# A change to a kernel

A Trainium2 kernel in Tile. Each change is traced through the code before it is run; then its result is given, and at the end why.

## The inputs

From the reference program:

~~~python
D_MODEL = 1024
BATCH = 1
SEQ = 256
DEPTH = 1
CHUNK = 64
HEAD_DIM = 64
N_BRANCH = 4
BRANCH_WIDTH = D_MODEL // N_BRANCH
CONV_WIDTH = 3
SC_WIDTH = BRANCH_WIDTH
SB_HEADS = BRANCH_WIDTH // HEAD_DIM
SB_WIDTH = SB_HEADS * HEAD_DIM
SB_BLOCK = 128
RW_HEADS = BRANCH_WIDTH // HEAD_DIM
RW_WIDTH = RW_HEADS * HEAD_DIM
RW_DECAY_LORA = 64
RW_A_LORA = 64
RW_GATE_LORA = 128
RW_GN_EPS = 64e-5
RW_DECAY_SCALE = math.exp(-0.5)
SG_GROUPS = 4
SG_WIDTH = BRANCH_WIDTH
SG_GROUP_WIDTH = SG_WIDTH // SG_GROUPS
SG_CHUNK = 128
D_FF = ((8 * D_MODEL // 3 + 127) // 128) * 128
RMS_EPS = 1e-6
LN_EPS = 1e-5
SC_OFF = 0
SB_OFF = SC_OFF + 3 * SC_WIDTH
RW_OFF = SB_OFF + 3 * SB_WIDTH
RW_COLS = 3 * RW_WIDTH + RW_DECAY_LORA + RW_A_LORA + RW_GATE_LORA
SG_OFF = RW_OFF + RW_COLS
GATE_OFF = SG_OFF + 2 * SG_WIDTH
IN_COLS = GATE_OFF + N_BRANCH * D_MODEL
DEPTH_2 = 2
N_A = DEPTH_2 // 2
N_B = DEPTH_2 - N_A
MIX_WIDTH = D_MODEL
MEM_LEN = 256
MEM_HEADS = 4
SWA_KV_HEADS = 4
EPS = 1e-6
def setup_inputs(seed=0):
    out = dict(first_inputs(seed))
    for name, value in second_inputs(seed + 1).items():
        if name != "x":
            out[name + "_2"] = value
    return out
def setup_inputs(seed=0):
    import zlib
    import numpy as np
    out = dict(_drawn_inputs(seed))
    spreads = {}
    factors = {'gate_b': 3.319,
     'rw_w2': 3.731,
     'rw_a0': 6.818,
     'rw_k_k': 8.0,
     'rw_k_a': 6.116,
     'rw_gn_g': 6.726,
     'rw_gn_b': 8.0,
     'sg_ln_g': 8.0,
     'sg_ln_b': 29.939,
     'sg_b': 5.686,
     'norm_mix_2': 4.231,
     'pool_scale_2': 4.195,
     'kv_norm_2': 8.0,
     'k_norm_2': 21.74,
     'q_norm_2': 22.258,
     'mem_norm_2': 8.0,
     'mem_q_norm_2': 8.0,
     'mem_k_norm_2': 8.0,
     'sinks_2': 64.0,
     'norm_mlp_2': 5.162}
    for name, (base, spread) in spreads.items():
        noise = np.random.default_rng([zlib.crc32(name.encode()), seed]).standard_normal(out[name].shape)
        drawn = base * np.exp(spread * noise) if base else spread * noise
        out[name] = jnp.asarray(drawn.astype(out[name].dtype))
    for name, factor in factors.items():
        out[name] = (out[name] * factor).astype(out[name].dtype)
    return out
~~~

## The kernel

This version passes the check below. Parts that the changes do not touch are left out, as marked.

~~~python
import math
from contextlib import ExitStack
import numpy as np
import concourse.bass as bass
from concourse import mybir
F32 = mybir.dt.float32
F32R = mybir.dt.float32r
I32 = mybir.dt.int32
AF = mybir.ActivationFunctionType
ALU = mybir.AluOpType
AX = mybir.AxisListType
P = 128
T = 256
D = 1024
KT = D // P
NFF = 2816 // P
NFF2 = 4096 // P
CH = 64
RMS_EPS = 1e-6
LN_EPS = 1e-5
GN_EPS = 64e-5
DECAY = math.exp(-0.5)
BIG = 1e30
LEVELS = (2, 4, 8, 16, 32)
WINDOWS = (2, 4, 8, 16)
POOL_BLOCKS = ((0, 0), (1, 0), (0, 1), (1, 1), (2, 1), (1, 2), (2, 2))
SWA_PAIRS = ((0, 3), (1, 4), (2, 5), (6, 9), (7, 10), (8, 11))
SLOPES = [2.0 ** (-8.0 * (h + 1) / 12.0) for h in range(12)]
def _constants():
# ... lines 30 to 37 left out
    mix = [
# ... lines 39 to 42 left out
        ("chunk", np.tile((np.arange(T) % CH != 0) * 1.0, (P, 1))),
# ... lines 44 to 63 left out
    tt = np.arange(P)
# ... lines 65 to 70 left out
def _pack(parts, dtype):
    offs, cols, at = {}, [], 0
    for name, a in parts:
        a = np.ascontiguousarray(a, dtype=dtype)
        offs[name] = (at, at + a.shape[1])
        at += a.shape[1]
        cols.append(a)
    return offs, np.ascontiguousarray(np.concatenate(cols, axis=1))
COFF, CARR, CDT = {}, {}, {}
# ... lines 80 to 82 left out
PARAM_COLS = [
# ... lines 84 to 93 left out
NPV = _at
def build(tc, I, out):
# ... lines 96 to 98 left out
        def __init__(self, engine):
            self.engine = engine
        def __getattr__(self, name):
            f = getattr(self.engine, name)
            def call(*a, **k):
                ins = f(*a, **k)
                if stepping[0] and hasattr(ins, "ins"):
                    tc.keep_in_program_order(ins)
                return ins
            return call
    V, S, G, TE = nc.vector, nc.scalar, nc.gpsimd, Pinned(nc.tensor)
    ctx = ExitStack()
    def pool(name, psum=False):
        kw = {"space": bass.MemoryType.PSUM} if psum else {}
        return tc.tile_pool(name=name, bufs=1, **kw)
    uid = [0]
    hp = [30]
    def nm(base):
        uid[0] += 1
        return f"{base}_{uid[0]}"
# ... lines 119 to 123 left out
    def psum_mm():
        return ps.tile([P, 512], F32, name=nm("mm"), tag="mm", bufs=3)
    def psum(f):
        tag, n = {"M": ("sa", 3), "A": ("sa", 3), "B": ("sb", 2)}[f]
        return ps.tile([P, 512], F32, name=nm("ps"), tag=tag, bufs=n)
    def t8():
        return ap8.tile([P, KT, T], F32, name=nm("a8"), tag="a8", bufs=4)
    def tok8():
        return ap8.tile([P, 2, D], F32, name=nm("a8"), tag="a8", bufs=4)
    class Pair:
        def __init__(self, h, l):
            self.h, self.l = h, l
        def __getitem__(self, i):
            return Pair(self.h[i], self.l[i])
    def pair(make):
        return Pair(make(), make())
    def pair8(p=None, tag="a8", bufs=4):
        return pair(lambda: (p or ap8).tile([P, KT, T], F32R, name=nm(tag), tag=tag, bufs=bufs))
    def scr(shape, name, f="M", bufs=None):
        small = shape[-1] < 64
        tag = name if bufs else ("t" if small else "s") + f
        n = bufs or (16 if small else {"M": 6, "A": 6, "B": 4}[f])
        return sp.tile(shape, F32, name=nm(name), tag=tag, bufs=n)
    def load_split(src, kt, n=256, tag="w", bufs=4, size=1024):
        raw = wp.tile([P, size], F32, name=nm("raw"), tag=tag + "raw", bufs=bufs)
        wh = wp.tile([P, size], F32R, name=nm("wh"), tag=tag + "h", bufs=bufs)
        wl = wp.tile([P, size], F32R, name=nm("wl"), tag=tag + "l", bufs=bufs)
        m = kt * n
        nc.sync.dma_start(out=raw[:, :m].rearrange("p (k n) -> p k n", n=n), in_=src)
        with tc.high_priority(offset=hp[0]):
            S.copy(wh[:, :m], raw[:, :m])
            V.tensor_tensor(out=wl[:, :m], in0=raw[:, :m], in1=wh[:, :m].bitcast(F32), op=ALU.subtract)
        return Pair(*(z[:, :m].rearrange("p (k n) -> p k n", n=n) for z in (wh, wl)))
    def mm3(o, a, b, first, last):
        TE.matmul(o, a.h, b.h, start=first, stop=False)
        TE.matmul(o, a.h, b.l, start=False, stop=False)
        TE.matmul(o, a.l, b.h, start=False, stop=last)
    def late(ins):
        tc.keep_in_program_order(ins)
    def urgent():
        return tc.high_priority(offset=40)
    def ft(x, k):
        return x[k] if isinstance(x, list) else x[:, k]
    side = []
    def tick():
        stepping[0] = True
        for entry in list(side):
            entry[2] += entry[1]
            while entry[2] >= 1 and entry in side:
                entry[2] -= 1
                if next(entry[0], entry) is entry:
                    side.remove(entry)
        stepping[0] = False
    def beside(g, wait=0, rate=0.5):
        entry = [g, rate, 1 - rate * (1 + wait)]
        side.append(entry)
        return entry
    def finish(*entries):
        for entry in entries or list(side):
            if entry in side:
                side.remove(entry)
                for _ in entry[0]:
                    pass
    def both(gs, wait=0):
        for i, g in enumerate(gs):
            beside(g, wait + i)
    def fm_block(src, x, kt=KT, pre=None, bank=psum_mm, first_half=None):
        o = [bank()[:, :T] for _ in range(2)]
        n = 2 if pre else 4
        for a in range(0, kt, n):
            b = min(a + n, kt)
            w = pre[a // n] if pre else load_split(src[:, a:b], b - a)
            if a and first_half:
                finish(first_half)
            for j in range(2):
                c = slice(j * P, j * P + P)
                for k in range(a, b):
                    mm3(o[j], w[:, k - a, c], ft(x, k), k == 0, k == kt - 1)
                tick()
        return o
    def tm_block(src, x):
        o = [psum_mm()[:, :T] for _ in range(2)]
        for a in range(0, KT, 4):
            w = load_split(src[:, a : a + 4], 4)
            for j in range(2):
                c = slice(j * P, j * P + P)
                for k in range(a, a + 4):
                    mm3(o[j], ft(x, k)[:, c], w[:, k - a], k == 0, k == KT - 1)
                tick()
        return o
    def wide_block(src, x, kt):
        o = [psum_mm() for _ in range(2)]
        for a in range(0, kt, 2):
            w = load_split(src[:, a : a + 2], 2, 512)
            for j in range(2):
                c = slice(j * P, j * P + P)
                for k in range(a, a + 2):
                    mm3(o[j], ft(x, k)[:, c], w[:, k - a], k == 0, k == kt - 1)
                tick()
        return o
    def features(h, ks, use, f="M"):
        for k0 in ks[::2]:
            o = psum(f)
            for i in range(4):
                k, j = k0 + i // 2, i % 2
                TE.transpose(o[:, i * P : i * P + P], h[:, j, k * P : k * P + P], ident)
            for k in (k0, k0 + 1):
                use(k, o[:, (k - k0) * T : (k - k0) * T + T])
            yield
    def split(x, src):
        S.copy(x.h, src)
        V.tensor_tensor(out=x.l, in0=src, in1=x.h.bitcast(F32), op=ALU.subtract)
    def split_scaled(x, src, g):
        S.mul(x.h, src, g)
        V.scalar_tensor_tensor(out=x.l, in0=src, scalar=g, in1=x.h.bitcast(F32), op0=ALU.mult, op1=ALU.subtract)
    def stt(o, a, sc, b, op0=ALU.mult, op1=ALU.add):
        return V.scalar_tensor_tensor(out=o, in0=a, scalar=sc, in1=b, op0=op0, op1=op1)
    def tt(o, a, b, op=ALU.mult):
        return V.tensor_tensor(out=o, in0=a, in1=b, op=op)
    def ts(o, a, s1, s2=None, op0=ALU.mult, op1=None):
        if s2 is None:
            V.tensor_scalar(out=o, in0=a, scalar1=s1, scalar2=None, op0=op0)
        else:
            return V.tensor_scalar(out=o, in0=a, scalar1=s1, scalar2=s2, op0=op0, op1=op1)
    def squares(x, f="M", pin=False):
        acc = scr([P, T], "ssa", f)
        for k in range(KT):
            sq = acc if k == 0 else scr([P, T], "ssq", f)
            i = S.activation(out=sq, in_=ft(x, k), func=AF.Square)
            if k:
                tt(acc, acc, sq, ALU.add)
            elif pin:
                late(i)
        return acc
    def token_sums(o, acc):
        for j in range(2):
            TE.matmul(o[:, j : j + 1], acc[:, j * P : j * P + P], ones[:, 0:1], start=True, stop=True)
        return o
    def power(r, z=None):
        G.tensor_tensor(out=r, in0=r if z is None else z, in1=mhalf[:, : r.shape[-1]], op=ALU.pow)
    def mean_sq(sqs, f="M", dst=None):
        r = scr([P, 2], "msq", f) if dst is None else dst
        ts(r, token_sums(psum(f)[:, 0:2], sqs), 1.0 / D, RMS_EPS, ALU.mult, ALU.add)
        return r
    class TokenSums:
        def __init__(self, name):
            self.ss = cp.tile([P, 2, 2], F32, name=nm("ss" + name), tag="ss", bufs=3)
        def add(self, z, j, cb):
            sq = scr([P, 512], "sqw", bufs=1)
            S.activation(out=sq, in_=z, func=AF.Square, accum_out=self.ss[:, j, cb : cb + 1])
        def mean(self, dst=None):
            r = scr([P, 2], "msq") if dst is None else dst
            tt(r, self.ss[:, :, 0], self.ss[:, :, 1], ALU.add)
            ts(r, r, 1.0 / D, RMS_EPS, ALU.mult, ALU.add)
            return r
    def spread(r, f="M"):
        o = psum(f)[:, :T]
        for j in range(2):
            TE.matmul(o[:, j * P : j * P + P], r[:, j : j + 1].to_broadcast([P, P]), ident, start=True, stop=True)
        return o
    def spread_sb(r, dst=None, f="M"):
        s = scr([P, T], "rstd", bufs=1) if dst is None else dst
        S.copy(s, spread(r, f))
        return s
    def head_sums(sq, f, o=None, at=0):
        o = psum(f) if o is None else o
        for j in range(2):
            TE.matmul(o[:, at + 2 * j : at + 2 * j + 2], sq[:, j * P : j * P + P], bones[:, 0:P:64],
                      start=True, stop=True)
        return o
    def widen_heads(tmp, r):
        late(V.tensor_copy(tmp, r.rearrange("p (k o) -> p k o", o=1).to_broadcast([P, r.shape[-1], 64])))
    def spread_heads(tmp, n, f):
        o = psum(f)[:, : n * P]
        for j in range(2):
            for k in range(n // 2):
                i = j * n + 2 * k
                TE.matmul(o[:, k * T + j * P : k * T + j * P + P], flat(tmp[:, i : i + 2]), ident,
                          start=True, stop=True)
        return o
    def together(*parts):
        parts = list(parts)
        while parts:
            parts = [g for g in parts if next(g, parts) is not parts]
            yield
    def load_const(p, key):
        t = p.tile([P, CARR[key].shape[1]], CDT[key], name=nm(key), tag=key)
        nc.sync.dma_start(out=t, in_=I[key])
        return lambda name: t[:, COFF[key][name][0] : COFF[key][name][1]]
    def flat(z):
        return z.rearrange("p a b -> p (a b)")
    def over(z, n):
        return z.rearrange("p (o k) -> p o k", o=1).to_broadcast([P, n, z.shape[-1]])
    pv = cp.tile([P, NPV], F32, name="pv")
    nc.sync.dma_start(out=pv, in_=I["pv"])
    FIRST = ((0, 1), (1, 2), (2, 4), (4, 6), (6, 8))
    xT = t8()
    for a, b in FIRST:
        nc.scalar.dma_start(out=xT[:, a:b], in_=I["xT"][:, a:b])
    def pvec(name, a=0, b=None):
        lo, hi = PV[name]
        return pv[:, lo + a : hi if b is None else lo + b]
    S.preload_act_table(AF.Sigmoid)
    mhalf = cp.tile([P, 8], F32, name="mhalf")
    G.memset(mhalf, -0.5)
    cold = scr([P, T], "cold")
    V.memset(cold, 0.0)
    o = psum_mm()[:, :T]
    for _ in range(7):
        TE.matmul(o, cold[:, :P], cold, start=True, stop=True)
    ph1 = ExitStack()
    m1 = ph1.enter_context(pool("m1"))
    def mt(shape, name, dt=F32, tag=None, bufs=1):
        return m1.tile(shape, dt, name=nm(name), tag=tag or name, bufs=bufs)
    def q2(name, f, dt=F32, shape=(P, 2, T)):
        return m1.tile(list(shape), dt, name=nm(name), tag="q" + f, bufs={"A": 16, "B": 10}[f])
    xp = pair8()
    z_first = {b: psum("M") for b in (3, 1)}
    for a, b in FIRST:
        for k in range(a, b):
            split_scaled(xp[:, k], xT[:, k], pvec("mix_norm_g", k, k + 1))
        for z, o in z_first.items():
            w = load_split(I["w_in"][6 + z][:, a:b], b - a)
            for j in range(2):
                for k in range(a, b):
                    mm3(o[:, j * T : j * T + T], w[:, k - a, j * P : j * P + P], xp[:, k], k + j == 0, k + j == KT)
    CB = load_const(cp, "cb")
    ident, bones, ones = CB("ident"), CB("bones"), CB("ones")
    rtok, rs = cp.tile([P, 2], F32, name="rtok"), scr([P, T], "rstd", bufs=1)
    def input_norm():
        sqs = squares(xT, pin=True)
        yield
        yield
        yield
        power(rtok, mean_sq(sqs, "B"))
        yield
        spread_sb(rtok, rs, "B")
    beside(input_norm(), 0, 1.0)
    omu = mt([P, 8], "omu")
    ts(omu, pvec("rw_mu"), -1.0, 1.0, ALU.mult, ALU.add)
    oka = mt([P, 2], "oka")
    ts(oka, pvec("rw_k_a"), -1.0, 1.0, ALU.mult, ALU.add)
    zq = [None] * 4
    def shifted(b, o):
        zq[b] = q2("zl", "A")
        for j in range(2):
            n = 2 * b + j
            z = scr([P, T], "zr")
            with urgent():
                tt(z, o[j], rs)
            S.mul(zq[b][:, j], z, omu[:, n : n + 1])
            stt(zq[b][:, j, 1:], z[:, : T - 1], pvec("rw_mu", n, n + 1), zq[b][:, j, 1:])
    for b in (0, 2):
        o = fm_block(I["w_in"][6 + b], xp)
        if b == 0:
            finish()
            for z in (3, 1):
                shifted(z, [z_first[z][:, j * T : j * T + T] for j in range(2)])
            wlo = q2("wlo", "A")
            nc.sync.dma_start(out=wlo, in_=I["lora"])
            CM = load_const(m1, "cm")
            CI = load_const(m1, "ci")
        shifted(b, o)
    r2, k2_, v2, xx = zq
    yh = {}
    def y_pair(name, f):
        yh[name] = pair(lambda: q2("y" + name, f, F32R))
        return yh[name]
    def rwkv():
        sig, av, gv = q2("sig", "A"), q2("av", "A"), q2("gv", "A")
        sgx = scr([P, T], "sgx", "A")
        S.activation(out=sgx, in_=xx[:, 1], func=AF.Sigmoid)
        th = scr([P, T], "th", "A")
        S.activation(out=th[0:64], in_=xx[0:64, 0], func=AF.Tanh)
        yield
        ow, oa, og_ = psum("A"), psum("A"), psum("A")
        for j in range(2):
            c = slice(j * P, j * P + P)
            jt = slice(j * T, j * T + T)
            TE.matmul(ow[:, jt], wlo[0:64, 0, c], th[0:64], start=True, stop=True)
            TE.matmul(oa[:, jt], wlo[64:128, 0, c], xx[64:128, 0], start=True, stop=True)
            TE.matmul(og_[:, jt], wlo[:, 1, c], sgx, start=True, stop=True)
        for j in range(2):
            jt = slice(j * T, j * T + T)
            S.activation(out=sig[:, j], in_=ow[:, jt], func=AF.Sigmoid, bias=pvec("rw_w0", j, j + 1))
            S.activation(out=av[:, j], in_=oa[:, jt], func=AF.Sigmoid, bias=pvec("rw_a0", j, j + 1))
        S.copy(flat(gv), og_)
        yield
        sraw, scum = q2("sraw", "A", shape=(P, 8, CH)), q2("scum", "A", shape=(P, 8, CH))
        for j in range(2):
            V.tensor_tensor_scan(out=flat(sraw[:, 4 * j : 4 * j + 4]), data0=CM("chunk"), data1=sig[:, j],
# ... lines 415 to 420 left out
        kkr, sq = q2("kkr", "A"), q2("sq", "A")
        for j in range(2):
            S.mul(kkr[:, j], k2_[:, j], pvec("rw_k_k", j, j + 1))
        S.activation(out=sq, in_=kkr, func=AF.Square)
# ... lines 425 to 435 left out
        S.activation(out=ex, in_=ex, func=AF.Exp, scale=-DECAY)
        S.activation(out=flat(epos), in_=flat(scum), func=AF.Exp, scale=DECAY)
        S.activation(out=eneg, in_=scum, func=AF.Exp, scale=-DECAY)
        S.activation(out=gfac[:, 0:7], in_=gfac[:, 0:7], func=AF.Exp, scale=-DECAY)
# ... lines 440 to 464 left out
        for b in range(2):
# ... lines 466 to 476 left out
            X, Y, PX = (q2(n, "A", shape=(P, 4, P)) for n in ("X", "Y", "PX"))
# ... lines 478 to 494 left out
            def half(z, w):
                return z.rearrange("p (n w m) -> p n w m", w=2, m=m)[:, :, w]
            def half4(z, w):
                return z.rearrange("p h (n w m) -> p h n w m", w=2, m=m)[:, :, :, w]
            def packed(o):
                return o[:, :256].rearrange("p (h n m) -> p h n m", h=4, m=m)
            def lmask(name):
                return CI(name).rearrange("p (o n m) -> p o n m", o=1, m=m).to_broadcast([P, 4, nb, m])
            def level(b, lhs, rhs, w):
                o = psum("A")
                for h in range(4):
                    TE.matmul(o[:, 64 * h : 64 * h + 64], lhs[:, h], half(rhs[:, h], w), start=True, stop=True)
                return packed(o)
# ... lines 508 to 585 left out
        gnb, sq = q2("gnb", "A"), q2("sq", "A")
# ... lines 587 to 593 left out
        S.activation(out=sq, in_=yt, func=AF.Square)
# ... lines 595 to 623 left out
    def gated_output(name, br, first=False):
        b = yh[name]
        for cb in range(2):
# ... lines 627 to 643 left out
            tick()
    def scaled_keys(dst, z, gain, f):
        sq = scr([P, T], "ssq", f)
        S.activation(out=sq, in_=z, func=AF.Square)
        S.mul(dst, z, gain)
        return sq
    def head_factor(r, sums, m, f):
        two = lambda y: y.rearrange("p (o a) -> p o a", o=2)
        stt(two(r), m.rearrange("p (a o) -> p a o", o=1).to_broadcast([P, 2, 2]), 64.0 * RMS_EPS, two(sums))
        power(r)
    def normed_keys(dst, sq, f, m):
        yield
        r = scr([P, 4], "rk4", f)
        head_factor(r, head_sums(sq, f)[:, 0:4], m, f)
        yield
        wide = scr([P, 4, 64], "rkx", f)
        widen_heads(wide, r)
        yield
        tt(dst, dst, spread_heads(wide, 2, f))
    mem_gain = cp.tile([P, 2], F32, name="mem_gain")
    stt(mem_gain, pvec("mem_k_norm_2"), 8.0, pvec("mem_q_norm_2"), ALU.mult, ALU.mult)
    swa_gain = cp.tile([P, 1], F32, name="swa_gain")
    stt(swa_gain, pvec("k_norm_2"), 8.0, pvec("q_norm_2"), ALU.mult, ALU.mult)
    mkv = [(cp.tile([P, 2, T], F32, name=f"mk{l}"), cp.tile([P, 2, 256], F32, name=f"mv{l}")) for l in range(2)]
    mmem, rmem = cp.tile([P, 2], F32, name="mmem"), cp.tile([P, 2], F32, name="rmem")
    hm = []
    memT = t8()
    def memory_norm():
        nc.sync.dma_start(out=memT, in_=I["memT"])
        for _ in range(6):
            yield
        sqs = squares(memT, "B")
        for _ in range(6):
            yield
        power(rmem, mean_sq(sqs, "B", mmem))
        yield
    def memory(l):
        if l == 0:
            t = [mt([P, 4, T], "mem", F32R, "at", 4) for _ in range(4)]
            hm.append([Pair(*(t[2 * i + k // 4][:, k % 4] for i in range(2))) for k in range(KT)])
        else:
            t = [q2("mem", "A", F32R) for _ in range(8)]
            hm.append([Pair(*(t[4 * i + k // 2][:, k % 2] for i in range(2))) for k in range(KT)])
        for k in range(KT):
            split_scaled(hm[l][k], memT[:, k], pvec("mem_norm_2", 8 * l + k, 8 * l + k + 1))
            yield
    def memory_keys(l):
        o = fm_block(I["w_mkv"][l, 0], hm[l])
        return [scaled_keys(mkv[l][0][:, j], o[j], mem_gain[:, l : l + 1], "B") for j in range(2)]
    def memory_keys_norm(l, sqs):
        return together(*(normed_keys(mkv[l][0][:, j], sqs[j], "B", mmem) for j in range(2)))
    def memory_values(l):
        o = tm_block(I["w_mkv"][l, 1], hm[l])
        for j in range(2):
            S.mul(mkv[l][1][:, j], o[j], rmem[:, j : j + 1])
    rw = beside(rwkv(), 0, 0.6)
    bsb, csb, cx, ac = (q2(n, "B") for n in ("bsb", "csb", "cx", "ac"))
    for dst, blk in ((bsb, 0), (csb, 1), (cx, 2)):
        o = fm_block(I["w_in"][blk], xp)
        with urgent():
            for j in range(2):
                tt(dst[:, j], o[j], rs)
    tt(cx, cx, csb)
    for j in range(2):
        S.mul(ac[:, j], cx[:, j], pvec("sc_conv_w", 4 + j, 5 + j))
        stt(ac[:, j, 1:], cx[:, j, : T - 1], pvec("sc_conv_w", 2 + j, 3 + j), ac[:, j, 1:])
        stt(ac[:, j, 2:], cx[:, j, : T - 2], pvec("sc_conv_w", j, j + 1), ac[:, j, 2:])
    tt(ac, ac, bsb)
    split(y_pair("sc", "B"), ac)
    sgb = mt([P, 2, P], "sgb")
    nc.sync.dma_start(out=sgb, in_=I["sgb"])
    wm, lngb = q2("sgw", "B", shape=(P, 4, P)), q2("lngb", "B")
    nc.sync.dma_start(out=wm, in_=I["sgw"])
    nc.sync.dma_start(out=lngb, in_=I["lngb"])
    tt(wm, wm, over(CM("tril"), 4))
    ug, vg = q2("ug", "B"), q2("vg", "B")
    o = fm_block(I["w_in"][10], xp)
    with urgent():
        for j in range(2):
            tt(ug[:, j], o[j], rs)
    S.activation(out=ug, in_=ug, func=AF.Gelu_apprx_tanh)
    o = tm_block(I["w_in"][11], xp)
    for j in range(2):
        S.activation(out=vg[:, j], in_=o[j], func=AF.Gelu_apprx_tanh, scale=rtok[:, j : j + 1])
    def spatial():
        y = y_pair("sg", "B")
        mvs = []
        for n in range(2):
            bst = scr([P, 6], "bst", "B")
            V.bn_stats(out=bst, in_=vg[:, n])
            mv = scr([P, 2], "mv", "B")
            V.bn_aggr(out=mv, in_=bst)
            ts(mv[:, 1:2], mv[:, 1:2], LN_EPS, op0=ALU.add)
            power(mv[:, 1:2])
            mvs.append(mv)
        yield
        for n, mv in enumerate(mvs):
            late(ts(vg[:, n], vg[:, n], mv[:, 0:1], mv[:, 1:2], ALU.subtract, ALU.mult))
            tt(vg[:, n], vg[:, n], lngb[:, 0])
            tt(vg[:, n], vg[:, n], lngb[:, 1], ALU.add)
        for n in range(2):
            yield
            o = psum("B")
            for g in range(4):
                TE.matmul(o[64 * (g % 2) : 64 * (g % 2) + 64, (g // 2) * P : (g // 2) * P + P],
                          vg[:, n, 64 * g : 64 * g + 64], wm[:, g], start=True, stop=True)
            nt = slice(n * P, n * P + P)
            mx = scr([P, 2, P], "mx", "B")
            tt(mx, o[:, :T].rearrange("p (j t) -> p j t", j=2), sgb, ALU.add)
            tt(mx, mx, ug[:, :, nt])
            split(y[:, :, nt], mx)
    sg = beside(spatial(), 0, 1.0)
    zero = mt([P, 1], "zero")
    G.memset(zero, 0.0)
    qbd = [q2("qbd", "B") for _ in range(2)]
    for z in qbd:
        G.memset(z, 0.0)
    o = fm_block(I["w_in"][3], xp)
    with urgent():
        for j in range(2):
            tt(qbd[j][0:64, 0], o[j][0:64], rs[0:64])
            tt(qbd[j][64:128, 1], o[j][64:128], rs[64:128])
    finish(sg)
    kT_ = q2("kT", "B")
    o = fm_block(I["w_in"][4], xp)
    with urgent():
        for j in range(2):
            tt(kT_[:, j], o[j], rs)
    vtm = q2("vtm", "B")
    o = tm_block(I["w_in"][5], xp)
    with urgent():
        for j in range(2):
            S.mul(vtm[:, j], o[j], rtok[:, j : j + 1])
    def sb_weights(o, nh, nk):
        beta, keep, incl = (q2(n, "B", shape=(P, 512)) for n in ("beta", "keep", "incl"))
        S.activation(out=beta, in_=o, func=AF.Sigmoid, scale=0.125)
        S.activation(out=keep, in_=o, func=AF.Sigmoid, scale=-0.125)
        b3, k3 = (z.rearrange("p (h k) -> p h k", h=nh)[:, :, nk - P :] for z in (beta, keep))
        tt(b3, b3, over(CM("sbm"), nh))
        tt(k3, k3, over(CM("sbi"), nh), ALU.max)
        for h in range(nh):
            hk = slice(h * nk, h * nk + nk)
            V.tensor_tensor_scan(out=incl[:, hk][:, ::-1], data0=keep[:, hk][:, ::-1], data1=zero.to_broadcast([P, nk]),
                                 initial=1.0, op0=ALU.mult, op1=ALU.add)
        tt(beta[:, :511], beta[:, :511], incl[:, 1:])
        return beta
    def sb_transposed(w):
        o = psum("B")
        for i in range(4):
            TE.transpose(o[:, i * P : i * P + P], w[:, i * P : i * P + P], ident)
        wT = q2("wT", "B", shape=(P, 512))
        S.copy(wT, o)
        return wT
    def stick_breaking():
        o = psum("B")
        for j in range(2):
            for h in range(2):
                TE.matmul(o[:, (2 * j + h) * P : (2 * j + h + 1) * P], qbd[j][:, h, :P], kT_[:, j, :P],
                          start=True, stop=True)
        w = sb_weights(o, 4, P)
# ... lines 804 to 838 left out
    def memories():
        yield from memory(0)
        yield from memory(1)
# ... lines 842 to 859 left out
    memory_values(0)
    r = sums.mean()
    power(r)
    ksq = memory_keys(1)
    finish()
    xn = tok8()
    for j in range(2):
        late(S.mul(xn[:, j], x2[:, j], r[:, j : j + 1]))
    xp = pair8()
    def normalised_features():
        yield from features(xn, range(KT), lambda k, z: split_scaled(xp[:, k], z, pvec("ffn_norm_g", k, k + 1)))
    nf = beside(normalised_features(), 0, 1.0)
    memory_values(1)
    finish(nf)
    beside(memory_keys_norm(1, ksq))
    ph1.close()
    phb = ExitStack()
    bp = phb.enter_context(pool("bp"))
    bands = bp.tile([P, 4, 2 * T], F32R, name="bands")
    ph2 = ExitStack()
    fp = ph2.enter_context(pool("fp"))
    ff = pair(lambda: fp.tile([P, NFF, T], F32R, name=nm("ff")))
    def conv3(o, n):
        a = scr([P, T], "cv", "A")
        tap = lambda i: pvec("ffn_conv_w", 44 * i + n, 44 * i + n + 1)
        S.mul(a, o, tap(2))
        stt(a[:, 1:], o[:, : T - 1], tap(1), a[:, 1:])
        stt(a[:, 2:], o[:, : T - 2], tap(0), a[:, 2:])
        return a
    for n in range(NFF):
        o = fm_block(I["w_up"][n], xp)
        ga, va = conv3(o[0], n), conv3(o[1], NFF + n)
        S.activation(out=ga, in_=ga, func=AF.Silu)
        tt(va, va, ga)
        split(ff[:, n], va)
        if n in (4, 8):
            i = n // 4 - 1
            raw = bp.tile([P, 4, 256], F32, name=nm("raw"), tag="raw")
            nc.sync.dma_start(out=raw, in_=I["bands"][:, i])
            for a in range(2):
                S.copy(bands[:, 2 * i + a], flat(raw[:, 2 * a : 2 * a + 2]))
    gf = pvec("final_norm_g")
    gm = cp.tile([P, KT], F32, name="gm")
    tt(gm, gf, pvec("norm_mix_2", 0, 8))
    gp = pair8()
    x3, y3 = tok8(), x2
    gfb = fp.tile([P, D], F32, name="gfb")
    nc.sync.dma_start(out=gfb, in_=I["gfb"])
    sums3, sumsy = TokenSums("x3"), TokenSums("y3")
    gm_split = lambda k, z: split_scaled(gp[:, k], z, gm[:, k : k + 1])
    for cb in range(2):
        o = wide_block(I["w_dn"][cb], ff, NFF)
        c = slice(512 * cb, 512 * cb + 512)
        for j in range(2):
            with urgent():
                tt(x3[:, j, c], o[j], x2[:, j, c], ALU.add)
        tf = beside(features(x3, range(4 * cb, 4 * cb + 4), gm_split), 1, 1.0)
        for j in range(2):
            sums3.add(x3[:, j, c], j, cb)
# ... lines 919 to 921 left out
    def final_norms():
        r1, r2, m2 = (cp.tile([P, 2], F32, name=n) for n in ("r1", "r2", "m2"))
        sums3.mean(r1)
        ts(r2, r1, RMS_EPS)
        tt(m2, sumsy.ss[:, :, 0], sumsy.ss[:, :, 1], ALU.add)
        stt(m2, m2, 1.0 / D, r2)
        power(r1)
        power(r2, m2)
        return r1, r2, m2
    def q_heads(p, z, f, bufs=2):
        qb = p.tile([P, T], F32, name=nm("qb"), tag="qb" + f, bufs=bufs)
        sq = p.tile([P, T], F32, name=nm("qsq"), tag="qsq" + f, bufs=bufs)
        S.activation(out=sq, in_=z, func=AF.Square)
        S.copy(qb, z)
        return qb, sq
    def attend(p, f, dst, q, m, kT, vt, vh, swa=None):
        qb, sq = q
# ... lines 939 to 946 left out
        sc = p.tile([P, 2, 2 * T], F32, name=nm("sc"), tag="sc" + f)
# ... lines 948 to 987 left out
        for a in range(2):
            o = psum(f)
            pieces = [(s, tb) for s in range(2) for tb in range(2) if (s + 1) * P <= nks[tb]]
            for i, (s, tb) in enumerate(pieces):
                TE.transpose(o[:, i * P : i * P + P], sc[:, a, tb * T + s * P : tb * T + s * P + P], ident)
            n = len(pieces) * P
            pT = p.tile([P, 512], F32, name=nm("pT"), tag="pT" + f, bufs=2)
# ... lines 995 to 1001 left out
        for s in range(2):
            n = T if s == 0 or swa is None else P
            for a in range(2):
                TE.matmul(o[hs[a], T - n :], vt[:, s, vh[a] * 64 : vh[a] * 64 + 64], pTs[a][:, s * T : s * T + n],
                          start=(s == 0), stop=(s == 1))
        split(dst, o)
    def mem_attention(p, l, qs, m, y):
        return [attend(p, "AB"[j], y[:, 6 + j], qs[j], m, mkv[l][0][:, j], mkv[l][1], (2 * j, 2 * j + 1)) for j in range(2)]
    def mlp(h, hp_, sums, l, use, tf):
        ph = ExitStack()
        p = ph.enter_context(pool(nm("mlp")))
        u = pair(lambda: p.tile([P, NFF2, T], F32R, name=nm("u")))
        rs2 = p.tile([P, 2], F32, name=nm("rs2"), tag="rs2")
        V.reciprocal(rs2, sums.mean())
        for nb in range(NFF2 // 2):
            o = fm_block(I["w_up2"][l, nb], hp_, first_half=None if nb else tf)
            for j in range(2):
                n = 2 * nb + j
                r = scr([P, T], "rl", "A")
                S.activation(out=r, in_=o[j], func=AF.Relu)
                sq = scr([P, T], "rq", "A")
                tt(sq, r, r)
                split(u[:, n], sq)
        hn = tok8()
        tf = None
        for cb in range(2):
            o = wide_block(I["w_dn2"][l, cb], u, NFF2)
            c = slice(512 * cb, 512 * cb + 512)
            for j in range(2):
                with urgent():
                    stt(hn[:, j, c], o[j], rs2[:, j : j + 1], h[:, j, c])
            tf = use(hn, cb)
        ph.close()
        return hn, tf
    def out_half(l, a, y, h, hn, done=None):
        tf = None
        for cb in range(2):
            o = wide_block(I["w_out2"][l, cb, :, a : a + 4], [y[:, a + k] for k in range(4)], 4)
            c = slice(512 * cb, 512 * cb + 512)
            for j in range(2):
                with urgent():
                    tt(hn[:, j, c], o[j], h(j, c), ALU.add)
            if done:
                tf = done(hn, cb)
        return tf
    def to_mlp(l):
        sums, g = TokenSums("h"), pair8()
        use = lambda k, z: split_scaled(g[:, k], z, pvec("norm_mlp_2", 8 * l + k, 8 * l + k + 1))
        def done(hn, cb):
            tf = beside(features(hn, range(4 * cb, 4 * cb + 4), use), 1, 1.0)
            for j in range(2):
                sums.add(hn[:, j, 512 * cb : 512 * cb + 512], j, cb)
            return tf
        return g, sums, done
    hp[0] = 10
    ph3 = ExitStack()
    pp = ph3.enter_context(pool("pp"))
    CQ = load_const(pp, "cq")
    y = pair8(pp, "y", 2)
    uh, ul = (pp.tile([P, 2, 768], F32R, name=n) for n in ("uh", "ul"))
    dp = pair(lambda: pp.tile([P, 6, T], F32R, name=nm("dp")))
    o = fm_block(I["w_in2"][0, 3], gp, first_half=tf)
    qs = [q_heads(pp, o[j], "AB"[j], 1) for j in range(2)]
    W0 = WINDOWS[-1]
    mains = tm_block(I["w_in2"][0, 2], gp)
    r1, r2, m2 = final_norms()
    att = mem_attention(pp, 0, qs, m2, y)
    def pool_tile(n):
        ws = [WINDOWS[(n * P + 64 * a) // 192] for a in range(2)]
        inv = pp.tile([P, T], F32, name=nm("inv"), tag="inv", bufs=2)
        G.tensor_copy(inv[:, W0:], CQ("invw")[:, n : n + 1].to_broadcast([P, T - W0]))
        G.tensor_copy(inv[:, :W0], CQ("invc")[:, n * W0 : n * W0 + W0])
        o = psum_mm()
        parts = [(ws[0], slice(0, P))] if ws[0] == ws[1] else [(ws[a], slice(64 * a, 64 * a + 64)) for a in range(2)]
        for i, (w, ch) in enumerate(parts):
            for tb in range(2):
                band = bands[:, WINDOWS.index(w), tb * T : tb * T + T]
                for z in (uh, ul):
                    TE.matmul(o[:, i * T : i * T + T], z[:, tb, n * P : n * P + P], band,
                              start=(tb == 0 and z is uh), stop=(tb == 1 and z is ul))
        dd = scr([P, T], "dd")
        for i, (w, ch) in enumerate(parts):
            z = o[ch, i * T : i * T + T]
            tt(dd[ch], z, inv[ch])
        split(dp[:, n], dd)
    def main_block(nb, o=None):
        o = o or tm_block(I["w_in2"][0, nb], gp)
        for tb in range(2):
            cs, rc = slice(256 * nb, 256 * nb + 256), r2[:, tb : tb + 1]
            S.mul(uh[:, tb, cs], o[tb], rc)
            stt(ul[:, tb, cs], o[tb], rc, uh[:, tb, cs].bitcast(F32), ALU.mult, ALU.subtract)
    def pool_product(g):
        w = load_split(I["pool"][g], 8, P)
        for n in range(3):
            ks = [i for i, (k, m) in enumerate(POOL_BLOCKS) if m == n]
            o = psum_mm()[:, :T]
            for i in ks:
                k = 3 * g + POOL_BLOCKS[i][0]
                mm3(o, w[:, i], dp[:, k], i == ks[0], i == ks[-1])
            m = 3 * g + n
            split_scaled(y[:, m], o, pvec("pool_scale_2", m, m + 1))
    def residual(j, c):
        S.mul(y3[:, j, c], y3[:, j, c], r1[:, j : j + 1])
        return y3[:, j, c]
    main_block(2, mains)
    both(att, 1)
    def tiles(ns):
        yield
        for n in ns:
            pool_tile(n)
            if n % 2 == 0:
                yield
    beside(tiles((5, 4, 3, 2)))
    main_block(1)
    main_block(0)
    pool_product(1)
    tick()
    pool_tile(1)
    pool_tile(0)
    finish()
    h1 = tok8()
    out_half(0, 4, y, residual, h1)
    pool_product(0)
    g, sums, done = to_mlp(0)
    tf = out_half(0, 0, y, lambda j, c: h1[:, j, c], h1, done)
    ph3.close()
    phb.close()
    kvp = []
    sums2 = TokenSums("h2")
    kv_split = lambda k, z: split_scaled(kvp[0][:, k], z, pvec("kv_norm_2", k, k + 1))
    def after_mlp(hn, cb):
        kvp.extend([] if kvp else [pair8()])
        tf = beside(features(hn, range(4 * cb, 4 * cb + 4), kv_split), 1, 1.0)
        for j in range(2):
            sums2.add(hn[:, j, 512 * cb : 512 * cb + 512], j, cb)
        return tf
    h2, tf = mlp(h1, g, sums, 0, after_mlp, tf)
    ph4 = ExitStack()
    wa = ph4.enter_context(pool("wa"))
    CS = load_const(wa, "cs")
    snk = wa.tile([P, 12], F32, name="snk")
    nc.gpsimd.dma_start(out=snk, in_=I["sinks"])
    bq = pair8(wa, "bq", 2)
    kn = wa.tile([P, 2, T], F32, name="kn")
    o = fm_block(I["w_kv"][0], kvp[0], first_half=tf)
    ksq = [scaled_keys(kn[:, j], o[j], swa_gain, "B") for j in range(2)]
    mtok, rtok = wa.tile([P, 2], F32, name="mtok"), wa.tile([P, 2], F32, name="rtok")
    def kv_norm():
        power(rtok, sums2.mean(mtok))
        yield
    beside(kv_norm(), 1)
    qf = beside(features(h2, range(KT), lambda k, z: split_scaled(bq[:, k], z, pvec("norm_mix_2", 8 + k, 9 + k)), "B"))
    o = tm_block(I["w_kv"][1], kvp[0])
    vt = wa.tile([P, 2, 256], F32, name="vt")
    for j in range(2):
        S.mul(vt[:, j], o[j], rtok[:, j : j + 1])
    beside(together(*(normed_keys(kn[:, j], ksq[j], "B", mtok) for j in range(2))))
    finish(qf)
    y = pair8(wa, "y", 2)
    def queries(nb):
        o = fm_block(I["w_in2"][1, nb], bq)
        return [q_heads(wa, o[j], "AB"[j]) for j in range(2)]
    def windowed(nb, qs):
        def one(j):
            n = 2 * nb + j
            heads = SWA_PAIRS[n]
            return attend(wa, "AB"[j], y[:, n], qs[j], mtok, kn[:, n // 3], vt,
                          (heads[0] // 3, heads[1] // 3),
                          {"bias": [CS(f"bias{h}") for h in heads], "sinks": snk[:, 2 * n : 2 * n + 2]})
        return [one(0), one(1)]
    qs = queries(0)
    for nb in range(3):
        both(windowed(nb, qs), 0)
        qs = queries(nb + 1)
    tick()
    tick()
    both(mem_attention(wa, 1, qs, mtok, y), 0)
    h3 = tok8()
    out_half(1, 0, y, lambda j, c: h2[:, j, c], h3)
    finish()
    g, sums, done = to_mlp(1)
    tf = out_half(1, 4, y, lambda j, c: h3[:, j, c], h3, done)
    ph4.close()
    def store(hn, cb):
        for j in range(2):
            c = slice(512 * cb, 512 * cb + 512)
            (nc.sync, nc.scalar)[j].dma_start(out=out[:, j, c], in_=hn[:, j, c])
    mlp(h3, g, sums, 1, store, tf)
    ctx.close()
def _host_arrays(i):
    i = {k: np.ascontiguousarray(v) for k, v in i.items()}
    def fm(a):
        return np.ascontiguousarray(a.T.reshape(-1, P, a.shape[0]).transpose(1, 0, 2))
    def blocks(w, c=256):
        k, n = w.shape
        return np.ascontiguousarray(w.reshape(k // P, P, n // c, c).transpose(2, 1, 0, 3))
    def cols(v):
        return v.reshape(-1, P).T
    def twice(v):
        return np.concatenate([v, v]).reshape(P, 1)
    def pairs(a, axis):
        n = a.shape[axis]
        head = lambda h: a[:, 64 * h : 64 * h + 64] if axis else a[64 * h : 64 * h + 64]
        parts = [head(h) for pr in SWA_PAIRS for h in pr]
        parts.append(a[:, 768:] if axis else a[768:])
        return np.concatenate(parts, axis=axis)
    A = {}
# ... lines 1209 to 1258 left out
def kernel(**inputs):
# ... lines 1260 to 1264 left out
    I = {
        name: nc.dram_tensor("in_" + name, a.shape, mybir.dt.from_np(a.dtype), kind="ExternalInput").ap()
        for name, a in arrays.items()
    }
    out = nc.dram_tensor("out_h", (P, 2, D), F32, kind="ExternalOutput").ap()
# ... lines 1270 to 1275 left out
~~~

## The check

Each version is built for the chip and then run in the instruction-level simulator with its race detector on. The run must end, and the outputs must be finite and agree with the reference within bounds. A version can fail by a data race, a semaphore race, a deadlock, NaN or inf, wrong values, a read of memory that it has not written, or a refusal by the build. The simulator fills memory that was never written with NaN and refuses most reads of bytes that still belong to an earlier tile. Tile gives a tile its slot at its first write; tiles of one tag take their slots in the order in which the code first writes them, while other ready work may be reordered; a deadlock over slots is found when the kernel is built.

## Change 1, to the kernel above

~~~diff
--- before.py
+++ after.py
@@ -187,29 +187,42 @@
     def both(gs, wait=0):
         for i, g in enumerate(gs):
             beside(g, wait + i)
-    def fm_block(src, x, kt=KT, pre=None, bank=psum_mm, first_half=None):
-        o = [bank()[:, :T] for _ in range(2)]
-        n = 2 if pre else 4
-        for a in range(0, kt, n):
-            b = min(a + n, kt)
-            w = pre[a // n] if pre else load_split(src[:, a:b], b - a)
-            if a and first_half:
+    def fm_part(o, w, x, a, b, kt=KT):
+        for j in range(2):
+            c = slice(j * P, j * P + P)
+            for k in range(a, b):
+                mm3(o[:, j * T : j * T + T], w[:, k - a, c], ft(x, k), k + j == 0, k + j == kt)
+            tick()
+    def tm_part(o, w, x, a, b):
+        for j in range(2):
+            c = slice(j * P, j * P + P)
+            for k in range(a, b):
+                mm3(o[:, j * T : j * T + T], ft(x, k)[:, c], w[:, k - a], k + j == 0, k + j == KT)
+            tick()
+    def fm_block(src, x):
+        o = psum_mm()
+        for a in (0, 4):
+            fm_part(o, load_split(src[:, a : a + 4], 4), x, a, a + 4)
+        return o
+    def fm_blocks(srcs, x, first_half):
+        os_ = [psum_mm() for _ in range(2)]
+        for a in (0, 4):
+            if a:
                 finish(first_half)
-            for j in range(2):
-                c = slice(j * P, j * P + P)
-                for k in range(a, b):
-                    mm3(o[j], w[:, k - a, c], ft(x, k), k == 0, k == kt - 1)
-                tick()
-        return o
+            for o, src in zip(os_, srcs):
+                fm_part(o, load_split(src[:, a : a + 4], 4), x, a, a + 4)
+                if a:
+                    yield o
+        for src in srcs[2:]:
+            yield fm_block(src, x)
+    def halves(o):
+        return [o[:, :T], o[:, T:]]
+    def pairs(o):
+        return o.rearrange("p (j t) -> p j t", j=2)
     def tm_block(src, x):
-        o = [psum_mm()[:, :T] for _ in range(2)]
-        for a in range(0, KT, 4):
-            w = load_split(src[:, a : a + 4], 4)
-            for j in range(2):
-                c = slice(j * P, j * P + P)
-                for k in range(a, a + 4):
-                    mm3(o[j], ft(x, k)[:, c], w[:, k - a], k == 0, k == KT - 1)
-                tick()
+        o = psum_mm()
+        for a in (0, 4):
+            tm_part(o, load_split(src[:, a : a + 4], 4), x, a, a + 4)
         return o
     def wide_block(src, x, kt):
         o = [psum_mm() for _ in range(2)]
@@ -343,10 +356,7 @@
         for k in range(a, b):
             split_scaled(xp[:, k], xT[:, k], pvec("mix_norm_g", k, k + 1))
         for z, o in z_first.items():
-            w = load_split(I["w_in"][6 + z][:, a:b], b - a)
-            for j in range(2):
-                for k in range(a, b):
-                    mm3(o[:, j * T : j * T + T], w[:, k - a, j * P : j * P + P], xp[:, k], k + j == 0, k + j == KT)
+            fm_part(o, load_split(I["w_in"][6 + z][:, a:b], b - a), xp, a, b)
     CB = load_const(cp, "cb")
     ident, bones, ones = CB("ident"), CB("bones"), CB("ones")
     rtok, rs = cp.tile([P, 2], F32, name="rtok"), scr([P, T], "rstd", bufs=1)
@@ -364,21 +374,23 @@
     oka = mt([P, 2], "oka")
     ts(oka, pvec("rw_k_a"), -1.0, 1.0, ALU.mult, ALU.add)
     zq = [None] * 4
+    def scaled(dst, o):
+        with urgent():
+            tt(dst, pairs(o), over(rs, 2))
     def shifted(b, o):
         zq[b] = q2("zl", "A")
+        z = q2("zr", "B")
+        scaled(z, o)
         for j in range(2):
             n = 2 * b + j
-            z = scr([P, T], "zr")
-            with urgent():
-                tt(z, o[j], rs)
-            S.mul(zq[b][:, j], z, omu[:, n : n + 1])
-            stt(zq[b][:, j, 1:], z[:, : T - 1], pvec("rw_mu", n, n + 1), zq[b][:, j, 1:])
+            S.mul(zq[b][:, j], z[:, j], omu[:, n : n + 1])
+            stt(zq[b][:, j, 1:], z[:, j, : T - 1], pvec("rw_mu", n, n + 1), zq[b][:, j, 1:])
     for b in (0, 2):
         o = fm_block(I["w_in"][6 + b], xp)
         if b == 0:
             finish()
             for z in (3, 1):
-                shifted(z, [z_first[z][:, j * T : j * T + T] for j in range(2)])
+                shifted(z, z_first[z])
             wlo = q2("wlo", "A")
             nc.sync.dma_start(out=wlo, in_=I["lora"])
             CM = load_const(m1, "cm")
@@ -688,21 +700,18 @@
             split_scaled(hm[l][k], memT[:, k], pvec("mem_norm_2", 8 * l + k, 8 * l + k + 1))
             yield
     def memory_keys(l):
-        o = fm_block(I["w_mkv"][l, 0], hm[l])
+        o = halves(fm_block(I["w_mkv"][l, 0], hm[l]))
         return [scaled_keys(mkv[l][0][:, j], o[j], mem_gain[:, l : l + 1], "B") for j in range(2)]
     def memory_keys_norm(l, sqs):
         return together(*(normed_keys(mkv[l][0][:, j], sqs[j], "B", mmem) for j in range(2)))
     def memory_values(l):
-        o = tm_block(I["w_mkv"][l, 1], hm[l])
+        o = halves(tm_block(I["w_mkv"][l, 1], hm[l]))
         for j in range(2):
             S.mul(mkv[l][1][:, j], o[j], rmem[:, j : j + 1])
     rw = beside(rwkv(), 0, 0.6)
     bsb, csb, cx, ac = (q2(n, "B") for n in ("bsb", "csb", "cx", "ac"))
     for dst, blk in ((bsb, 0), (csb, 1), (cx, 2)):
-        o = fm_block(I["w_in"][blk], xp)
-        with urgent():
-            for j in range(2):
-                tt(dst[:, j], o[j], rs)
+        scaled(dst, fm_block(I["w_in"][blk], xp))
     tt(cx, cx, csb)
     for j in range(2):
         S.mul(ac[:, j], cx[:, j], pvec("sc_conv_w", 4 + j, 5 + j))
@@ -717,12 +726,9 @@
     nc.sync.dma_start(out=lngb, in_=I["lngb"])
     tt(wm, wm, over(CM("tril"), 4))
     ug, vg = q2("ug", "B"), q2("vg", "B")
-    o = fm_block(I["w_in"][10], xp)
-    with urgent():
-        for j in range(2):
-            tt(ug[:, j], o[j], rs)
+    scaled(ug, fm_block(I["w_in"][10], xp))
     S.activation(out=ug, in_=ug, func=AF.Gelu_apprx_tanh)
-    o = tm_block(I["w_in"][11], xp)
+    o = halves(tm_block(I["w_in"][11], xp))
     for j in range(2):
         S.activation(out=vg[:, j], in_=o[j], func=AF.Gelu_apprx_tanh, scale=rtok[:, j : j + 1])
     def spatial():
@@ -758,19 +764,16 @@
     qbd = [q2("qbd", "B") for _ in range(2)]
     for z in qbd:
         G.memset(z, 0.0)
-    o = fm_block(I["w_in"][3], xp)
+    o = halves(fm_block(I["w_in"][3], xp))
     with urgent():
         for j in range(2):
             tt(qbd[j][0:64, 0], o[j][0:64], rs[0:64])
             tt(qbd[j][64:128, 1], o[j][64:128], rs[64:128])
     finish(sg)
     kT_ = q2("kT", "B")
-    o = fm_block(I["w_in"][4], xp)
-    with urgent():
-        for j in range(2):
-            tt(kT_[:, j], o[j], rs)
+    scaled(kT_, fm_block(I["w_in"][4], xp))
     vtm = q2("vtm", "B")
-    o = tm_block(I["w_in"][5], xp)
+    o = halves(tm_block(I["w_in"][5], xp))
     with urgent():
         for j in range(2):
             S.mul(vtm[:, j], o[j], rtok[:, j : j + 1])
@@ -887,7 +890,7 @@
         stt(a[:, 2:], o[:, : T - 2], tap(0), a[:, 2:])
         return a
     for n in range(NFF):
-        o = fm_block(I["w_up"][n], xp)
+        o = halves(fm_block(I["w_up"][n], xp))
         ga, va = conv3(o[0], n), conv3(o[1], NFF + n)
         S.activation(out=ga, in_=ga, func=AF.Silu)
         tt(va, va, ga)
@@ -1013,15 +1016,12 @@
         u = pair(lambda: p.tile([P, NFF2, T], F32R, name=nm("u")))
         rs2 = p.tile([P, 2], F32, name=nm("rs2"), tag="rs2")
         V.reciprocal(rs2, sums.mean())
-        for nb in range(NFF2 // 2):
-            o = fm_block(I["w_up2"][l, nb], hp_, first_half=None if nb else tf)
-            for j in range(2):
-                n = 2 * nb + j
-                r = scr([P, T], "rl", "A")
-                S.activation(out=r, in_=o[j], func=AF.Relu)
-                sq = scr([P, T], "rq", "A")
-                tt(sq, r, r)
-                split(u[:, n], sq)
+        for nb, o in enumerate(fm_blocks([I["w_up2"][l, nb] for nb in range(NFF2 // 2)], hp_, tf)):
+            r = p.tile([P, 2 * T], F32, name=nm("rl"), tag="rl", bufs=2)
+            S.activation(out=r, in_=o, func=AF.Relu)
+            sq = p.tile([P, 2 * T], F32, name=nm("sq"), tag="sq", bufs=2)
+            tt(sq, r, r)
+            split(u[:, 2 * nb : 2 * nb + 2], pairs(sq))
         hn = tok8()
         tf = None
         for cb in range(2):
@@ -1060,10 +1060,15 @@
     y = pair8(pp, "y", 2)
     uh, ul = (pp.tile([P, 2, 768], F32R, name=n) for n in ("uh", "ul"))
     dp = pair(lambda: pp.tile([P, 6, T], F32R, name=nm("dp")))
-    o = fm_block(I["w_in2"][0, 3], gp, first_half=tf)
-    qs = [q_heads(pp, o[j], "AB"[j], 1) for j in range(2)]
+    o, mains = psum_mm(), psum_mm()
+    for a in (0, 4):
+        if a:
+            finish(tf)
+        fm_part(o, load_split(I["w_in2"][0, 3][:, a : a + 4], 4), gp, a, a + 4)
+        if a:
+            qs = [q_heads(pp, z, "AB"[j], 1) for j, z in enumerate(halves(o))]
+        tm_part(mains, load_split(I["w_in2"][0, 2][:, a : a + 4], 4), gp, a, a + 4)
     W0 = WINDOWS[-1]
-    mains = tm_block(I["w_in2"][0, 2], gp)
     r1, r2, m2 = final_norms()
     att = mem_attention(pp, 0, qs, m2, y)
     def pool_tile(n):
@@ -1085,7 +1090,7 @@
             tt(dd[ch], z, inv[ch])
         split(dp[:, n], dd)
     def main_block(nb, o=None):
-        o = o or tm_block(I["w_in2"][0, nb], gp)
+        o = halves(o or tm_block(I["w_in2"][0, nb], gp))
         for tb in range(2):
             cs, rc = slice(256 * nb, 256 * nb + 256), r2[:, tb : tb + 1]
             S.mul(uh[:, tb, cs], o[tb], rc)
@@ -1143,23 +1148,25 @@
     nc.gpsimd.dma_start(out=snk, in_=I["sinks"])
     bq = pair8(wa, "bq", 2)
     kn = wa.tile([P, 2, T], F32, name="kn")
-    o = fm_block(I["w_kv"][0], kvp[0], first_half=tf)
+    mtok, rtok = wa.tile([P, 2], F32, name="mtok"), wa.tile([P, 2], F32, name="rtok")
+    o, vo = psum_mm(), psum_mm()
+    for a in (0, 4):
+        if a:
+            finish(tf)
+            power(rtok, sums2.mean(mtok))
+        fm_part(o, load_split(I["w_kv"][0][:, a : a + 4], 4), kvp[0], a, a + 4)
+        tm_part(vo, load_split(I["w_kv"][1][:, a : a + 4], 4), kvp[0], a, a + 4)
+    o, vo = halves(o), halves(vo)
     ksq = [scaled_keys(kn[:, j], o[j], swa_gain, "B") for j in range(2)]
-    mtok, rtok = wa.tile([P, 2], F32, name="mtok"), wa.tile([P, 2], F32, name="rtok")
-    def kv_norm():
-        power(rtok, sums2.mean(mtok))
-        yield
-    beside(kv_norm(), 1)
     qf = beside(features(h2, range(KT), lambda k, z: split_scaled(bq[:, k], z, pvec("norm_mix_2", 8 + k, 9 + k)), "B"))
-    o = tm_block(I["w_kv"][1], kvp[0])
     vt = wa.tile([P, 2, 256], F32, name="vt")
     for j in range(2):
-        S.mul(vt[:, j], o[j], rtok[:, j : j + 1])
+        S.mul(vt[:, j], vo[j], rtok[:, j : j + 1])
     beside(together(*(normed_keys(kn[:, j], ksq[j], "B", mtok) for j in range(2))))
     finish(qf)
     y = pair8(wa, "y", 2)
     def queries(nb):
-        o = fm_block(I["w_in2"][1, nb], bq)
+        o = halves(fm_block(I["w_in2"][1, nb], bq))
         return [q_heads(wa, o[j], "AB"[j]) for j in range(2)]
     def windowed(nb, qs):
         def one(j):
~~~

### Trace

**1. The diff in order.**
- `fm_part`/`tm_part` replace the inner loops. Both 256-column halves now go into one `[P, 512]` PSUM tile, with flags `k + j == 0` and `k + j == kt`.
- `fm_block`/`tm_block` take one "mm" slot (3 bufs) instead of two, and the `kt`, `pre`, `bank` and `first_half` arguments go. `fm_blocks`, `halves` and `pairs` are new.
- The `z_first` loop calls `fm_part`, which also ticks.
- `scaled` is one 3-D multiply. In `shifted`, `z` moves from tag "sM" to `q2("zr", "B")` (tag qB, 10 bufs).
- `memory_keys`, `memory_values`, ug, vg, qbd, kT_, vtm, w_up, `main_block` and `queries` adapt to the new return type.
- `mlp` gains tags "rl" and "sq" in its own pool, 2 bufs each of `[P, 512]`.
- The pp and wa openings interleave two blocks over `a`. `power(rtok, sums2.mean(mtok))` moves out of `kv_norm`.

**2. Accumulation flags in a shared bank.** Does the second half lose or inherit data? With kt = 8 and a = 0, j=0 k=0 gives 0, so start is True. Then k=1..3 add, and j=1 k=0 gives 1, so start is False. At a = 4, j=0 runs k=4..7 (sums 4..7), and j=1 k=7 gives 8, which is stop. No other pair gives 0 or 8, since j=0 k=8 does not exist. The Trainium skill says that a `first_mm` matmul clears the written bits of the whole 2 KiB bank on the quadrants it writes, and that a later unflagged matmul overwrites where the bit is clear. The tile is exactly 512 fp32, one bank, and the output covers all 128 partitions. So j=1 k=0 overwrites and its later matmuls add. The single start precedes every write of j=1, so no partial sum is wiped.

**3. Could the scheduler place j=1 before the start?** The j=0 k=0 matmul needs `w.h`, `x.h` at k=0 and the slot. The j=1 one needs the same three: in `tm_part` the column slice differs, but `split_scaled` writes each `xp[:, k]`, `gp[:, k]`, `hm[l][k]` and `kvp[0][:, k]` across all T columns in one instruction per half of the pair. Both become ready together, and two TensorE accesses to one tile keep queue order. The skill states that matmuls start and complete in program order. No reordering opens here.

**4. Two open groups in `fm_blocks`, pp and wa.** Each group has its own `psum_mm()` tile, hence its own bank. First writes come in order: `os_[0]` then `os_[1]`; `o` then `mains`; `o` then `vo`. Two of three slots are held; the third block of `fm_blocks` takes the third slot, and the first is freed by the Relu on `o`. No cycle over "mm".

**5. `finish(first_half)` and late halves of x.** At a = 0 only k=0..3 are read. These come from the cb=0 features entry. It starts at 1 - 1·2 = -1; in `out_half` the cb=1 `wide_block` makes 4 ticks, giving 0, 1, 1, 1, so it steps at ticks 2 and 3 and ends at tick 4. Both yields of `range(4)` are therefore in the code before the up blocks. k=4..7 are read only after `finish(tf)` at a = 4. For pp, `wide_block` with kt = 22 gives 22 ticks, more than enough. For `kvp`, kt = 32 gives 32.

**6. Tick counts.** `fm_block` and `tm_block` still tick 4 times each. The pp opening ticks 8 times, as the two blocks did before. `z_first` ticks with `side` empty, before `beside(input_norm())`. After `normed_keys` is queued in wa, `queries(0)` still gives 4 ticks, so the phase between it and `windowed` is unchanged.

**7. `scaled` and shapes.** `pairs(o)` is [P, 2, 256]; `over(rs, 2)` is [P, 2, 256] with a zero-step middle dim; the destinations are `[P, 2, T]` tiles. It is one VectorE instruction with a single PSUM input, which the skill allows. `rs` is written by `input_norm`, which `finish()` completes before the first `shifted`. The nested `pairs` in `_host_arrays` lives in another scope.

**8. Tag qB.** Four zr tiles, then bsb, csb, cx, ac, then sc.h and sc.l, make 10. The next, sgw, needs a release, and the first zr is finished after its `S.mul` and `stt`, whose outputs are in qA (4 zl of 16). Later tiles meet the same long-lived set as before. Does a zr wait on a later qB tile? No, its readers need only `omu`, `pv` and zl. This closes without a deadlock.

**9. `mlp`.** `r` is [P, 512], Relu reads the full bank, and `sq` is [P, 512]. `u[:, 2*nb : 2*nb + 2]` is [P, 2, 256] against `pairs(sq)`; the last trip nb = 15 writes 30 and 31 of 32. The rl chain ends at `tt(sq, r, r)` and the sq chain at `split`, so 2 bufs rotate. Added space is 8 KiB in a phase with 64 KiB for u, 32 for a8, 48 for weights and about 30 of known small items; that is well under 208 KiB, though some pool lines are left out.

**10. wa section.** `mtok` and `rtok` are allocated before the loop. `sums2.add` ran for both cb inside `mlp`, so `mean(mtok)` reads four written columns. `power` then writes `rtok`, ahead of `S.mul(vt[:, j], vo[j], rtok…)`. `finish(qf)` now runs all features at once; each takes a "sb" slot and frees it by its own split. `bq` is complete before `queries(0)`.

**11. Engines sharing a bank.** `conv3` reads halves of one bank with ScalarE and VectorE, and both now touch one tile. The skill makes a collision of two engines on one bank an error; the framework orders any same-bank pair of two engines within a tensor, so these are serialised.

**12. Remaining names.** `o or tm_block(...)` in `main_block` now tests a tile instead of a list; nothing printed gives a tile a false truth value. `gated_output`, `stick_breaking` and lines 842 to 859 are partly left out, and whether they call a removed argument cannot be seen. No printed caller of `fm_block` passes one.

**13. Forecast.** No fault was found. The riskiest new access is the unflagged first matmul of the second half, in every block. It is closed by `k + j == 0`, which puts the one start ahead of it in a bank that no other group shares. The truth test on `mains` and the unseen callers remain as small risks. A pass is expected.

Verdict before the run: it passes the check (chance of passing: 83 in 100).

### Result

The version passed the check.

## Why change 1 passed

A near version read memory that it had not written, or went out of bounds:

~~~text
RuntimeError: Attempt to read data for sbuf tensor rtok_7863 (id: 1082) accessed memory that's potentially conflicting with
  - u_1021_5995 (line 1016, 
~~~

From that version to this one:

~~~diff
--- before.py
+++ after.py
@@ -1149,17 +1149,14 @@
     bq = pair8(wa, "bq", 2)
     kn = wa.tile([P, 2, T], F32, name="kn")
+    mtok, rtok = wa.tile([P, 2], F32, name="mtok"), wa.tile([P, 2], F32, name="rtok")
     o, vo = psum_mm(), psum_mm()
     for a in (0, 4):
         if a:
             finish(tf)
+            power(rtok, sums2.mean(mtok))
         fm_part(o, load_split(I["w_kv"][0][:, a : a + 4], 4), kvp[0], a, a + 4)
         tm_part(vo, load_split(I["w_kv"][1][:, a : a + 4], 4), kvp[0], a, a + 4)
     o, vo = halves(o), halves(vo)
     ksq = [scaled_keys(kn[:, j], o[j], swa_gain, "B") for j in range(2)]
-    mtok, rtok = wa.tile([P, 2], F32, name="mtok"), wa.tile([P, 2], F32, name="rtok")
-    def kv_norm():
-        power(rtok, sums2.mean(mtok))
-        yield
-    beside(kv_norm(), 1)
     qf = beside(features(h2, range(KT), lambda k, z: split_scaled(bq[:, k], z, pvec("norm_mix_2", 8 + k, 9 + k)), "B"))
     vt = wa.tile([P, 2, 256], F32, name="vt")
~~~

The place that could most easily have broken is the read `S.mul(vt[:, j], vo[j], rtok[:, j : j + 1])`. Here `power(rtok, sums2.mean(mtok))` stands inside the `a` loop, after `finish(tf)`, so `rtok` is written in the code before that read, and the framework then orders the two.

In the near version the write sat in `kv_norm`, queued by `beside(kv_norm(), 1)`. Its entry starts at 1 - 0.5·2 = 0 and needs two `tick()` calls. Its value matrix product had already been moved up into the loop, so no tick lay between `beside` and the `S.mul`. `finish(qf)` runs only `qf`, and the first ticks came in `queries(0)`. The read of `rtok` therefore preceded its first write, and the bytes still belonged to a `u` tile of the closed `mlp` pool. The message names exactly `rtok` and a `u` tile; that the reader is this `S.mul` is likely, since the message is cut.

The kernel before the change held because `tm_block(I["w_kv"][1], kvp[0])` stood in between: four ticks, with `power` emitted on the second.

The rule, from the task's check and the message: the simulator refuses most reads of a tile before its first write, when its bytes still belong to an earlier tile.

On a chip. No chip run of this version is shown, and a pass in the simulator leaves that open.

The trace in hindsight. The forecast was right. Step 10 decided it: "`power` then writes `rtok`, ahead of `S.mul`". The last step instead names the unflagged first matmul of the second half as the riskiest access; that is sound in step 2, but the near version broke at `rtok`.



Step 12 left the truth test in `o or tm_block(...)` open, and callers in left-out lines; the pass settles both for the build and simulator. Step 9's space sum rested partly on left-out pool lines, and the build accepted it.

To carry over. When a block that calls `tick()` is moved earlier, count again the ticks between each `beside(...)` and the first read of what its generator writes; with too few, and no `finish` of that entry before the read, the read precedes the write in the code.
